# A change to a kernel

A Trainium2 kernel in Tile for eight cores. Each change is traced through the code before it is run; then its result is given, and at the end why.

## The inputs

From the reference program:

~~~python
D_MODEL = 1024
BATCH = 1
SEQ = 512
DEPTH = 1
CHUNK = 64
Q_BLOCK = 128
HEAD_DIM = 64
N_HEADS_DSA = 8
N_HEADS_SB = 8
IDX_HEADS = 8
IDX_DIM = 64
TOPK_MAX = 256
N_REL_BUCKETS = 32
REL_MAX_DIST = 128
D_FF = 2816
CONV_WIDTH = 3
LN_EPS = 1e-5
DEEPNORM_ALPHA = (2.0 * DEPTH) ** 0.25
DEEPNORM_BETA = (8.0 * DEPTH) ** -0.25
WIDTH_DSA = N_HEADS_DSA * HEAD_DIM
WIDTH_SB = N_HEADS_SB * HEAD_DIM
IN_SIZES = (WIDTH_DSA, WIDTH_DSA, WIDTH_DSA, IDX_HEADS * IDX_DIM, IDX_DIM, IDX_HEADS,
            WIDTH_SB, WIDTH_SB, WIDTH_SB, D_MODEL, D_MODEL)
N_IN = sum(IN_SIZES)
IN_OFFSETS = tuple(int(o) for o in np.cumsum(IN_SIZES)[:-1])
kernel_name = 'hybrid_dsa_stickbreak_convffn_deepnorm'
_drawn_inputs = setup_float32
def setup_float32(seed: int = 0) -> dict:
    key = jax.random.key(0)
    ks = jax.random.split(key, 16)
    f32 = jnp.float32
    nrm = lambda k, shape, scale: jax.random.normal(k, shape, f32) * scale
    return {
        'x': nrm(ks[0], (BATCH, SEQ, D_MODEL), 1.0),
        'rel_bias': nrm(ks[1], (N_REL_BUCKETS, N_HEADS_DSA), 0.5),
        'w_in': nrm(ks[2], (DEPTH, D_MODEL, N_IN), D_MODEL ** -0.5),
        'b_gates': nrm(ks[3], (DEPTH, 2, D_MODEL), 0.02),
        'w_branch_dsa': nrm(ks[4], (DEPTH, WIDTH_DSA, D_MODEL), WIDTH_DSA ** -0.5),
        'w_branch_sb': nrm(ks[5], (DEPTH, WIDTH_SB, D_MODEL), WIDTH_SB ** -0.5),
        'w_out': nrm(ks[6], (DEPTH, D_MODEL, D_MODEL), DEEPNORM_BETA * D_MODEL ** -0.5),
        'ln1_g': 1.0 + nrm(ks[7], (DEPTH, D_MODEL), 0.02),
        'ln1_b': nrm(ks[8], (DEPTH, D_MODEL), 0.02),
        'w_ffn_in': nrm(ks[9], (DEPTH, D_MODEL, 2 * D_FF), D_MODEL ** -0.5),
        'conv_w': nrm(ks[10], (DEPTH, CONV_WIDTH, D_FF), CONV_WIDTH ** -0.5),
        'conv_b': nrm(ks[11], (DEPTH, D_FF), 0.02),
        'w_ffn_out': nrm(ks[12], (DEPTH, D_FF, D_MODEL), DEEPNORM_BETA * D_FF ** -0.5),
        'ln2_g': 1.0 + nrm(ks[13], (DEPTH, D_MODEL), 0.02),
        'ln2_b': nrm(ks[14], (DEPTH, D_MODEL), 0.02),
    }
def setup_float32(seed=0):
    import zlib
    import numpy as np
    out = dict(_drawn_inputs(seed))
    spreads = {}
    factors = {'rel_bias': 2.856,
     'b_gates': 33.916,
     'ln1_g': 2.73,
     'ln1_b': 2.835,
     'conv_b': 8.0,
     'ln2_g': 7.491,
     'ln2_b': 7.867}
    for name, (base, spread) in spreads.items():
        noise = np.random.default_rng([zlib.crc32(name.encode()), seed]).standard_normal(out[name].shape)
        drawn = base * np.exp(spread * noise) if base else spread * noise
        out[name] = __import__('jax').numpy.asarray(drawn.astype(out[name].dtype))
    for name, factor in factors.items():
        out[name] = (out[name] * factor).astype(out[name].dtype)
    return out
def setup_inputs():
    return {k: jnp.asarray(v).astype(jnp.bfloat16) for k, v in setup_float32(0).items()}
~~~

## The kernel

This version passes the check below.

~~~python
import numpy as np
import ml_dtypes
import concourse.bass as bass
from concourse import mybir
from concourse.masks import make_identity
BF = mybir.dt.bfloat16
F32 = mybir.dt.float32
AF = mybir.ActivationFunctionType
ALU = mybir.AluOpType
AX = mybir.AxisListType
NEG = -1.0e30
ALPHA = 2.0 ** 0.25
EPS = 1e-5
ALL = [list(range(8))]
def input_shard_spec():
    return {}
def _bucket(rel):
    nb, max_exact = 16, 8
    side = np.where(rel > 0, nb, 0)
    n = np.abs(rel)
    nf = np.maximum(n, 1).astype(np.float32)
    large = max_exact + (
        np.log(nf / np.float32(max_exact)).astype(np.float32)
        / np.float32(np.log(128 / max_exact))
        * np.float32(nb - max_exact)
    ).astype(np.int32)
    large = np.minimum(large, nb - 1)
    return side + np.where(n < max_exact, n, large)
def _consts():
    bf = ml_dtypes.bfloat16
    p = np.arange(128)
    ident = (p[:, None] == p[None, :]).astype(np.float32)
    negtri = np.where(p[:, None] >= p[None, :], -1.0, 0.0)
    negones = np.full((128, 128), -1.0)
    diagneg = np.where(p[:, None] >= p[None, :], NEG, 0.0)
    keep = np.where(p[:, None] < p[None, :], 1.0, 0.0)
    e64 = ((p[:, None] % 64) == (p[None, :] % 64)).astype(np.float32)
    flip = (p[:, None] == (p[None, :] // 64) * 64 + 63 - p[None, :] % 64).astype(np.float32)
    cb = np.concatenate([ident, negtri, negones, diagneg, keep, e64, flip, e64 * (p[:, None] < 64), e64 * (p[:, None] >= 64)], 1).astype(bf)
    swap = (p[:, None] == (p[None, :] ^ 64)).astype(np.float32)
    cf = np.concatenate([swap, 0.5 * e64], 1).astype(np.float32)
    rel = np.arange(1024) - 511
    oh = (np.arange(32)[:, None] == _bucket(rel)[None, :]).astype(bf)
    s = np.arange(512)
    mrow = np.zeros((8, 3, 512), np.float32)
    for r in range(8):
        mrow[r, 0] = np.where(s >= 64 * (r + 1), NEG, 0.0)
        mrow[r, 1] = -(s // 16) * 16 * 2.0 ** -40
        mrow[r, 2] = -(s % 16) * 2.0 ** -40
    return cb, cf, oh, mrow.astype(bf)
def kernel(tc, ins, outs):
    nc = tc.nc
    out = outs[0][0]
    cb_np, cf_np, oh_np, mrow_np = _consts()
    cb_d = nc.inline_tensor(cb_np, name="cb_tab")
    cf_d = nc.inline_tensor(cf_np, name="cf_tab")
    oh_d = nc.inline_tensor(oh_np, name="oh_tab")
    mrow_d = nc.inline_tensor(mrow_np, name="mrow_tab")
    pid = nc.sync.partition_id()
    pida = nc.scalar.partition_id()
    x = ins["x"][0]
    w_in = ins["w_in"][0].rearrange("(a p) c -> p a c", p=128)
    with (
        tc.sbuf_pool(name="sb", bufs=1) as P,
        tc.psum_pool(name="ps", bufs=8) as PS,
        tc.tile_pool(name="dr", bufs=1, space=bass.MemoryType.DRAM) as DR,
    ):
        cnt = [0]
        def sb(shape, dt=BF, name=None, tag=None):
            cnt[0] += 1
            nm = name or f"t{cnt[0]}"
            return P.tile(shape, dt, name=nm, tag=tag or nm)
        def ps(shape, dt=F32, name=None):
            cnt[0] += 1
            return PS.tile(shape, dt, name=name or f"p{cnt[0]}", tag="ps")
        def mm(o, l, r, start, stop):
            nc.tensor.matmul(o, l, r, start=start, stop=stop)
        V, A, G, T, SY = nc.vector, nc.scalar, nc.gpsimd, nc.tensor, nc.sync
        ET = mybir.EngineType
        sched = tc.manual_schedule(engines={ET.PE, ET.Activation, ET.DVE, ET.Pool, ET.SP})
        sched.__enter__()
        xin = sb([128, 4, 1024], name="xin", tag="TA")
        for a in range(4):
            SY.dma_start(out=xin[:, a], in_=x[a * 128:(a + 1) * 128, :])
        pid = nc.sync.partition_id()
        ident = sb([128, 128], name="ident")
        make_identity(nc, ident[:])
        pidg = nc.gpsimd.partition_id()
        wkq = sb([128, 8, 136], name="wkq", tag="TJ")
        SY.dma_start(out=wkq[:, :, 64:136], in_=w_in[:, :, 2048:2120])
        SY.dma_start(out=wkq[:, :, 0:64], in_=w_in[:, :, bass.ds(pid * 64 + 1536, 64)])
        xo = sb([128, 512], name="xo")
        for h in range(2):
            SY.dma_start(out=xo[h * 64:(h + 1) * 64], in_=x[bass.ds(pid * 64, 64), h * 512:(h + 1) * 512])
        e64a = sb([128, 64], name="e64a")
        G.tensor_tensor(e64a[:], ident[:, 0:64], ident[:, 64:128], op=ALU.add)
        ones3 = sb([3, 64], name="ones3")
        G.memset(ones3[:], 1.0)
        mhalf = sb([128, 1], F32, name="mhalf")
        G.memset(mhalf[:], -0.5)
        mrow = sb([3, 512], name="mrow")
        G.dma_start(out=mrow[:], in_=mrow_d[bass.ds(pidg, 1)].rearrange("o a s -> (o a) s"))
        cf = sb([128, 2, 128], F32, name="cf")
        G.dma_start(out=cf[:], in_=cf_d[:, :].rearrange("p (a b) -> p a b", a=2))
        oh = sb([32, 576], name="oh")
        G.dma_start(out=oh[:], in_=oh_d[:, bass.ds(pidg * (-64) + 448, 576)])
        rb = sb([32, 8], name="rb")
        G.dma_start(out=rb[:], in_=ins["rel_bias"][:, :])
        wqk = {}
        for nm, off in (("q", 0), ("k", 512), ("v", 1024)):
            wqk[nm] = sb([128, 8, 2, 64], name=f"wp_{nm}")
            for j in range(2):
                SY.dma_start(out=wqk[nm][:, :, j], in_=w_in[:, :, bass.ds(pid * 64 + (off + 2120 * j), 64)])
        r1 = sb([18, 128], name="r1")
        G.dma_start(out=r1[0:8], in_=ins["ln1_g"][0].rearrange("(a p) -> a p", p=128))
        G.dma_start(out=r1[8:16], in_=ins["ln1_b"][0].rearrange("(a p) -> a p", p=128))
        G.dma_start(out=r1[16:18], in_=ins["b_gates"][0].rearrange("g (a p) -> (g a) p", p=128)[bass.ds(pidg * 2, 2), :])
        c1 = sb([4, 352], name="c1")
        G.dma_start(out=c1[0:3], in_=ins["conv_w"][0][:, bass.ds(pidg * 352, 352)])
        G.dma_start(out=c1[3:4], in_=ins["conv_b"][:, bass.ds(pidg * 352, 352)])
        us = sb([128, 3, 514], name="us", tag="TF")
        xT = sb([128, 8, 512], name="xT", tag="TC")
        kqps = ps([128, 512], name="kqps")
        def kq_mm(a):
            cs = slice(a * 128, (a + 1) * 128)
            for k in range(8):
                nc.tensor.matmul(kqps[:, cs], wkq[:, k, 0:128], xT[:, k, cs], start=k == 0, stop=k == 7)
        for a in range(4):
            pt0 = ps([128, 4, 128], BF)
            pt1 = ps([128, 4, 128], BF)
            for k in range(8):
                T.transpose((pt0, pt1)[k // 4][:, k % 4], xin[:, a, k * 128:(k + 1) * 128], ident[:])
            V.tensor_copy(xT[:, 0:4, a * 128:(a + 1) * 128], pt0[:])
            A.copy(xT[:, 4:8, a * 128:(a + 1) * 128], pt1[:])
            if a:
                kq_mm(a - 1)
        kq_mm(3)
        qiT = sb([64, 512], name="qiT", tag="TM")
        qi_ev = A.copy(qiT[:], kqps[0:64])
        cb = sb([128, 9, 128], name="cb")
        cbi = SY.dma_start(out=cb[:], in_=cb_d[:, :].rearrange("p (a b) -> p a b", a=9))
        tc.add_manual_dep(
            cbi.ins, qi_ev.ins.name,
            mybir.DependencyInfo(mybir.DependencyClass.Sync, mybir.DependencyReason.DATA),
            reason="hold",
        )
        negtri, negones, diagneg, keep, e64, flip, e64lo, e64hi = (cb[:, i] for i in range(1, 9))
        wg = sb([128, 8, 256], name="wg", tag="TF")
        SY.dma_start(out=wg[:], in_=w_in[:, :, bass.ds(pid * 256 + 3656, 256)])
        qir = sb([128, 8, 64], name="qir")
        with tc.collective(replica_groups=ALL, shared_outs=[qir[64:128]], sems=1) as cc:
            (r,) = cc.sems
            n = cc.remote_dma_broadcast_einops(qir[64:128], qiT[:].rearrange("p (s t) -> p s t", s=8), remote_sem=r, rearrange="R p S t -> S p R t")
            cc.wait_inc(r, n, acquire=[qir[64:128]])
        kiT = sb([128, 512], name="kiT", tag="TI")
        V.tensor_copy(kiT[64:128], kqps[64:128])
        pt = ps([128, 4, 2, 64], BF)
        for c in range(4):
            T.transpose(pt[:, c], xo[:, c * 128:(c + 1) * 128], ident[:])
        xoT = sb([128, 2, 4, 2, 64], name="xoT")
        for j in range(2):
            V.tensor_copy(xoT[:, :, :, j], pt[:].rearrange("p c h t -> p h c t"))
        xoTk = xoT[:].rearrange("p h c j t -> p (h c) j t")
        wps = ps([128, 8])
        for k in range(8):
            mm(wps[:], xoTk[:, k].rearrange("p j t -> p (j t)"), wkq[:, k, 128:136], k == 0, k == 7)
        wsel = sb([128, 4], F32, name="wsel")
        V.tensor_copy(wsel[0:64], wps[0:64, 0:8:2])
        V.tensor_copy(wsel[64:128], wps[64:128, 1:8:2])
        sw = sb([128, 4, 64], name="sw")
        for p in range(4):
            V.tensor_scalar(sw[:, p], e64a[:], wsel[:, p:p + 1], None, ALU.mult)
        qT = sb([128, 512], name="qT")
        pq = ps([128, 512])
        for k in range(8):
            mm(pq[:], wqk["q"][:, k].rearrange("p j c -> p (j c)"), xT[:, k], k == 0, k == 7)
        A.activation(qT[:], pq[:], AF.Copy, scale=0.125)
        rl = sb([128, 4, 512], name="rl", tag="TD")
        for p in range(4):
            dps = ps([128, 512])
            mm(dps[:], qir[64:128, 2 * p:2 * p + 2].rearrange("p h t -> p (h t)"), kiT[64:128], True, True)
            if p % 2 == 0:
                A.activation(rl[:, p], dps[:], AF.Relu)
            else:
                V.tensor_scalar(rl[:, p], dps[:], 0.0, None, ALU.max)
        scps = ps([128, 256])
        hsl = [slice(0, 64), slice(64, 128)]
        hcs = [slice(0, 256), slice(256, 512)]
        for h in range(2):
            mm(scps[hsl[h]], ones3[:], mrow[:, hcs[h]], True, False)
        for p in range(4):
            for h in range(2):
                mm(scps[hsl[h]], sw[:, p], rl[:, p, hcs[h]], False, p == 3)
        sc = sb([128, 256], F32, name="sc")
        V.tensor_copy(sc[:], scps[:])
        wk = sb([128, 256], F32, name="wkb")
        top = sb([128, 128], F32, name="top")
        src = sc
        for i in range(16):
            V.max(top[:, 8 * i:8 * i + 8], src[:])
            if i < 15:
                V.match_replace(wk[:], top[:, 8 * i:8 * i + 8], src[:], -3.0e38)
                src = wk
        vec = sb([8, 576], name="vec")
        for j in range(2):
            vps = ps([8, 288])
            mm(vps[:], rb[:], oh[:, j * 288:(j + 1) * 288], True, True)
            A.copy(vec[:, j * 288:(j + 1) * 288], vps[:])
        vecd = DR.tile([8, 576], BF, name="vecd")
        SY.dma_start(out=vecd[:], in_=vec[:])
        bias = sb([128, 4, 512], name="bias", tag="TE")
        vap = vecd[:]
        for h2 in range(2):
            SY.dma_start(
                out=bias[h2 * 64:(h2 + 1) * 64],
                in_=bass.AP(vap.tensor, h2 * 576, [[1, 64], [1152, 4], [1, 512]]),
            )
        kT = sb([128, 512], name="kT")
        pk = ps([128, 512])
        for k in range(8):
            mm(pk[:], wqk["k"][:, k].rearrange("p j c -> p (j c)"), xT[:, k], k == 0, k == 7)
        A.copy(kT[:], pk[:])
        pv = ps([128, 4, 128])
        for s in range(4):
            for k in range(8):
                mm(pv[:, s], xT[:, k, s * 128:(s + 1) * 128], wqk["v"][:, k].rearrange("p j c -> p (j c)"), k == 0, k == 7)
        va = sb([128, 4, 64], name="va")
        vs = sb([128, 4, 64], name="vs")
        A.copy(va[:], pv[:, :, 0:64])
        qr = sb([64, 8, 64], name="qr")
        ek = sb([64, 8, 512], name="ek")
        ev = sb([128, 8, 4, 64], name="ev")
        with tc.collective(replica_groups=ALL, shared_outs=[qr[:], ek[:], ev[:]], sems=1) as cc:
            (r,) = cc.sems
            n = cc.remote_dma_broadcast_einops(qr[:], qT[0:64].rearrange("p (s t) -> p s t", s=8), remote_sem=r, rearrange="R p S t -> S p R t")
            n += cc.remote_dma_broadcast_einops(ek[:], kT[0:64], remote_sem=r, repeat="R p s -> S p R s")
            n += cc.remote_dma_broadcast_einops(ev[:], va[:], remote_sem=r, repeat="R p a d -> S p R a d")
            cc.wait_inc(r, n, acquire=[qr[:], ek[:], ev[:]])
        z01 = ps([128, 512])
        z13 = ps([128, 512])
        z2 = ps([128, 256])
        zt = [z01[:], z13[:, 0:384], z2[:], z13[:, 384:512]]
        L = [sb([128, 512 - 128 * j], name=f"L{j}") for j in range(4)]
        AT = [sb([128, 512 - 128 * j], name=f"AT{j}") for j in range(4)]
        kS, qS = kT[64:128], qT[64:128]
        for j in range(4):
            nc.tensor.matmul(zt[j], kS[:, j * 128:(j + 1) * 128], qS[:, j * 128:512], start=j < 3, stop=True, skip_group_check=True)
            nc.tensor.matmul(zt[j][:, 0:128], ident[:], diagneg, start=False, stop=True, skip_group_check=True)
        for j in (3, 2, 1, 0):
            A.activation(L[j][:], zt[j], AF.Softplus)
        A.copy(vs[:], pv[:, :, 64:128])
        ptr = ps([128, 18], BF)
        T.transpose(ptr[:], r1[:], ident[0:18, 0:18])
        cols = sb([128, 18], F32, name="cols")
        A.copy(cols[:], ptr[:])
        bg = sb([128, 2], F32, name="bg")
        A.mul(bg[:], cols[:, 16:18], 0.5)
        cvc = sb([128, 3, 4], F32, name="cvc")
        ptc = ps([128, 3, 4], BF)
        for i, m in enumerate((128, 128, 96)):
            T.transpose(ptc[0:m, i], c1[:, i * 128:i * 128 + m], ident[0:4, 0:4])
        A.copy(cvc[:, 0:2], ptc[:, 0:2])
        A.copy(cvc[0:96, 2], ptc[0:96, 2])
        gt = sb([128, 2, 512], name="gt")
        for j in range(2):
            pg = ps([128, 512])
            for k in range(8):
                mm(pg[:], wg[:, k, j * 128:(j + 1) * 128], xT[:, k], k == 0, k == 7)
            A.activation(gt[:, j], pg[:], AF.Tanh, bias=bg[:, j:j + 1], scale=0.5)
        gr = sb([128, 8, 2, 64], name="gr")
        with tc.collective(replica_groups=ALL, shared_outs=[gr[:]], sems=1) as cc:
            (r,) = cc.sems
            n = cc.remote_dma_broadcast_einops(gr[:], gt[:].rearrange("p j (s t) -> p j s t", s=8), remote_sem=r, rearrange="R p j S t -> S p R j t")
            cc.wait_inc(r, n, acquire=[gr[:]])
        gta = gr[:, 0:4].rearrange("p r j t -> p (r j) t")
        gtb = sb([128, 8, 64], name="gtb")
        G.tensor_scalar(gtb[:], gr[:, 4:8].rearrange("p r j t -> p (r j) t"), 1.0, None, ALU.add)
        for j in (3, 2, 1, 0):
            for jj in range(j + 1, 4):
                o = (jj - j) * 128
                nc.tensor.matmul(zt[j][:, o:], negones, L[jj][:], start=False, stop=False, skip_group_check=True)
            nc.tensor.matmul(zt[j], negtri, L[j][:], start=False, stop=True, skip_group_check=True)
            A.activation(AT[j][:], zt[j], AF.Exp)
        yps = ps([64, 512])
        for j in range(4):
            mm(yps[:, j * 128:512], vs[:, j], AT[j][:], j == 0, j == 3)
        ysT = sb([64, 512], name="ysT", tag="TI")
        A.activation(ysT[:], yps[:], AF.Copy, scale=0.5)
        ysr = sb([64, 8, 64], name="ysr")
        with tc.collective(replica_groups=ALL, shared_outs=[ysr[:]], sems=1) as cc:
            (r,) = cc.sems
            n = cc.remote_dma_broadcast_einops(ysr[:], ysT[:].rearrange("p (s t) -> p s t", s=8), remote_sem=r, rearrange="R p S t -> S p R t")
            cc.wait_inc(r, n, acquire=[ysr[:]])
        bulk = []
        def bload(dst, src_):
            i = SY.dma_start(out=dst, in_=src_)
            if len(bulk) >= 3:
                tc.add_manual_dep(
                    i.ins, bulk[-3].ins.name,
                    mybir.DependencyInfo(mybir.DependencyClass.Sync, mybir.DependencyReason.DATA),
                    reason="pace",
                )
            bulk.append(i)
        wbs = sb([64, 8, 1024], name="wbs")
        wbs_s = ins["w_branch_sb"][0].rearrange("(h d) c -> d h c", d=64)
        for i in range(4):
            bload(wbs[:, 2 * i:2 * i + 2], wbs_s[:, 2 * i:2 * i + 2])
        wo = sb([128, 8, 1024], name="wo")
        wo_s = ins["w_out"][0].rearrange("(a p) c -> p a c", p=128)
        for i in range(8):
            bload(wo[:, i], wo_s[:, i])
        wbd = sb([128, 4, 1024], name="wbd", tag="TB")
        wbd_s = ins["w_branch_dsa"][0].rearrange("(a p) c -> p a c", p=128)
        for i in range(4):
            bload(wbd[:, i], wbd_s[:, i])
        lnb = {}
        for nm in ("ln1_g", "ln1_b", "ln2_g", "ln2_b"):
            lnb[nm] = sb([128, 512], name=nm + "r")
            ap = ins[nm][:]
            for h in range(2):
                bload(lnb[nm][h * 64:(h + 1) * 64], bass.AP(ap.tensor, h * 512, [[0, 64], [1, 512]]))
        w1 = sb([128, 8, 2, 352], name="w1")
        w1_s = ins["w_ffn_in"][0].rearrange("(a p) c -> p a c", p=128)
        for i in range(4):
            for j in range(2):
                bload(w1[:, 2 * i:2 * i + 2, j], w1_s[:, 2 * i:2 * i + 2, bass.ds(pid * 352 + 2816 * j, 352)])
        w2 = sb([128, 3, 8, 1024], name="w2")
        w2_s = ins["w_ffn_out"][0].rearrange("(r f) c -> f r c", r=8)
        for i, m in enumerate((128, 128, 96)):
            for rr in range(8):
                bload(w2[0:m, i, rr], w2_s[i * 128:i * 128 + m, rr])
        lg = [ps([128, 512], name=f"lg{p}") for p in range(4)]
        for p in range(4):
            mm(lg[p][:], flip, bias[:, p], True, False)
            for h2 in range(2):
                mm(lg[p][h2 * 64:(h2 + 1) * 64], qr[:, 2 * p + h2], ek[:, 2 * p + h2], False, False)
        pyb = ps([128, 8, 64])
        for ds in range(8):
            for h in range(8):
                mm(pyb[:, ds], wbs[:, h, ds * 128:(ds + 1) * 128], ysr[:, h], h == 0, h == 7)
        yb = sb([128, 8, 64], name="yb", tag="TH")
        A.copy(yb[:], pyb[:])
        mB = sb([128, 8, 64], name="mB")
        G.tensor_tensor(mB[:], gtb[:], yb[:], op=ALU.mult)
        b64 = sb([128, 128], name="b64")
        G.memset(b64[:], 0.0)
        for h in range(2):
            G.memset(b64[h * 64:(h + 1) * 64, h * 64:(h + 1) * 64], 0.5)
        dg = sb([128, 3, 3, 128], name="dg", tag="TJ")
        for i, m in enumerate((128, 128, 96)):
            for j in range(3):
                G.tensor_scalar(dg[0:m, i, j, 0:m], ident[0:m, 0:m], cvc[0:m, i, j:j + 1], None, ALU.mult)
        tps = ps([128, 128])
        mm(tps[:], cf[:, 0], top[:], True, True)
        cand = sb([128, 129], F32, name="cand")
        V.tensor_copy(cand[:, 127:128], top[:, 127:128])
        V.tensor_copy(cand[:, 128:129], tps[:, 127:128])
        V.tensor_tensor(cand[:, 0:127], top[:, 0:127], tps[:, 126::-1], op=ALU.min)
        thr = sb([128, 1], F32, name="thr")
        V.reduce_max(thr[:], cand[:], axis=AX.X)
        thr2 = sb([128, 1], F32, name="thr2")
        V.tensor_scalar(thr2[:], thr[:], -1.0e29, None, ALU.max)
        msk = sb([128, 256], name="msk")
        V.tensor_scalar(msk[:], sc[:], thr2[:], NEG, ALU.is_lt, ALU.mult)
        rps = ps([128, 512], name="rps")
        for k in range(8):
            for h in range(2):
                mm(rps[h * 64:(h + 1) * 64], mB[:, k], wo[:, k, h * 512:(h + 1) * 512], k == 0, False)
        nmx = sb([128, 4], F32, name="nmx")
        sm = sb([128, 4], F32, name="sm")
        rs = sb([128, 4], F32, name="rs")
        pr = sb([128, 4, 512], name="pr", tag="TD")
        pT = sb([128, 4, 4, 128], name="pT", tag="TE")
        yps2 = ps([128, 4, 64], name="yps2")
        for p in range(4):
            for h in range(2):
                mm(lg[p][:, h * 256:(h + 1) * 256], (e64lo, e64hi)[h], msk[:], False, h == 1)
        for p in range(4):
            V.tensor_reduce(nmx[:, p:p + 1], lg[p][:], AX.X, ALU.max, negate=True)
            A.activation(pr[:, p], lg[p][:], AF.Exp, bias=nmx[:, p:p + 1], accum_out=sm[:, p:p + 1])
        for p in range(4):
            ptp = ps([128, 4, 128], BF)
            for s in range(4):
                T.transpose(ptp[:, s], pr[:, p, s * 128:(s + 1) * 128], ident[:])
            V.tensor_copy(pT[:, p], ptp[:])
            for s in range(4):
                for h2 in range(2):
                    sl = slice(h2 * 64, (h2 + 1) * 64)
                    mm(yps2[sl, p], ev[:, 2 * p + h2, s], pT[:, p, s, sl], s == 0, s == 3)
        V.reciprocal(rs[:], sm[:])
        rsd = sb([128, 4, 64], name="rsd")
        for p in range(4):
            V.tensor_scalar(rsd[:, p], e64a[:], rs[:, p:p + 1], None, ALU.mult)
        bcp = ps([128, 4, 64])
        mm(bcp[:], b64[:], rsd[:], True, True)
        bc = sb([128, 4, 64], F32, name="bc")
        A.copy(bc[:], bcp[:])
        yaT = sb([128, 4, 64], name="yaT")
        V.tensor_tensor(yaT[:], yps2[:], bc[:], op=ALU.mult)
        mA = sb([128, 8, 64], name="mA")
        for q in range(2):
            pya = ps([128, 4, 64])
            for d in range(4):
                ds = 4 * q + d
                for p in range(4):
                    mm(pya[:, d], wbd[:, p, ds * 128:(ds + 1) * 128], yaT[:, p], p == 0, p == 3)
            V.scalar_tensor_tensor(mA[:, 4 * q:4 * q + 4], gta[:, 4 * q:4 * q + 4], 1.0, pya[:], ALU.add, ALU.mult)
        for k in range(8):
            for h in range(2):
                mm(rps[h * 64:(h + 1) * 64], mA[:, k], wo[:, k, h * 512:(h + 1) * 512], False, k == 7)
        def ln_stats(r_):
            st = sb([128, 6], F32)
            V.bn_stats(st[:], r_[:])
            mv = sb([128, 2], F32)
            V.bn_aggr(mv[:], st[:])
            V.scalar_tensor_tensor(mv[:, 1:2], mv[:, 0:1], mv[:, 0:1], mv[:, 1:2], ALU.mult, ALU.add)
            pm = ps([128, 2])
            mm(pm[:], cf[:, 1], mv[:], True, True)
            mu = sb([128, 2], F32)
            V.tensor_copy(mu[:], pm[:])
            tv = sb([128, 1], F32)
            V.scalar_tensor_tensor(tv[:], mu[:, 0:1], mu[:, 0:1], mu[:, 1:2], ALU.mult, ALU.subtract)
            vv = sb([128, 1], F32)
            V.tensor_scalar(vv[:], tv[:], -1.0, EPS, ALU.mult, ALU.add)
            rstd = sb([128, 1], F32)
            G.tensor_tensor(rstd[:], vv[:], mhalf[:], op=ALU.pow)
            return mu, rstd
        r_ = sb([128, 512], F32, name="rsum", tag="TG")
        V.scalar_tensor_tensor(r_[:], xo[:], ALPHA, rps[:], ALU.mult, ALU.add)
        mu, rstd = ln_stats(r_)
        xn = sb([128, 512], name="xn")
        V.tensor_scalar(xn[:], r_[:], mu[:, 0:1], rstd[:], ALU.subtract, ALU.mult)
        x1b = sb([128, 2, 4, 64], name="x1b", tag="TM")
        ptx = [ps([128, 2, 2, 64], BF), ps([128, 2, 2, 64], BF)]
        for c in range(4):
            T.transpose(ptx[c % 2][:, c // 2], xn[:, c * 128:(c + 1) * 128], ident[:])
        for h in range(2):
            for c in range(4):
                gc, bc_ = cols[:, h * 4 + c:h * 4 + c + 1], cols[:, 8 + h * 4 + c:9 + h * 4 + c]
                if c % 2:
                    A.activation(x1b[:, h, c], ptx[1][:, c // 2, h], AF.Identity, bias=bc_, scale=gc)
                else:
                    V.tensor_scalar(x1b[:, h, c], ptx[0][:, c // 2, h], gc, bc_, ALU.mult, ALU.add)
        e1t = sb([128, 2, 8, 4, 64], name="e1t", tag="TC")
        e1 = [e1t[:, h] for h in range(2)]
        with tc.collective(replica_groups=ALL, shared_outs=[e1[0], e1[1]], sems=2) as cc:
            n = [cc.remote_dma_broadcast_einops(e1[h], x1b[:, h], remote_sem=cc.sems[h], repeat="R p c t -> S p R c t") for h in range(2)]
            for h in range(2):
                cc.wait_inc(cc.sems[h], n[h], acquire=[e1[h]])
        x1r = sb([128, 512], F32, name="x1r")
        G.tensor_tensor(x1r[:], xn[:], lnb["ln1_g"][:], op=ALU.mult)
        G.tensor_tensor(x1r[:], x1r[:], lnb["ln1_b"][:], op=ALU.add)
        MS = (128, 128, 96)
        up = [ps([128, 512], name=f"up{i}") for i in range(3)]
        gp = [ps([128, 512], name=f"gp{i}") for i in range(3)]
        def ffn_in(i, h, j):
            m = MS[i]
            pp = (up, gp)[j]
            for c in range(4):
                k = h * 4 + c
                mm(pp[i][0:m], w1[:, k, j, i * 128:i * 128 + m], e1[h][:, :, c], k == 0, k == 7)
        G.memset(us[:, :, 0:2], 0.0)
        hg = sb([128, 3, 512], name="hg")
        hT = [sb([128, 512], name=f"hT{i}") for i in range(3)]
        hr = [sb([128, 8, 64], name=f"hr{i}") for i in range(3)]
        def conv(i):
            m = MS[i]
            pc = ps([128, 512])
            for j in range(3):
                mm(pc[0:m], dg[0:m, i, j, 0:m], us[0:m, i, j:j + 512], j == 0, j == 2)
            A.activation(hg[0:m, i], pc[0:m], AF.Gelu_apprx_tanh, bias=cvc[0:m, i, 3:4])
        def evac_u(i):
            V.tensor_copy(us[0:MS[i], i, 2:514], up[i][0:MS[i]])
        def mulh(i):
            m = MS[i]
            V.tensor_tensor(hT[i][0:m], hg[0:m, i], gp[i][0:m], op=ALU.mult)
        for j in range(2):
            for i in range(3):
                ffn_in(i, 0, j)
        ffn_in(0, 1, 0)
        evac_u(0)
        ffn_in(1, 1, 0)
        evac_u(1)
        conv(0)
        ffn_in(0, 1, 1)
        mulh(0)
        conv(1)
        ffn_in(2, 1, 0)
        evac_u(2)
        ffn_in(1, 1, 1)
        mulh(1)
        conv(2)
        ffn_in(2, 1, 1)
        mulh(2)
        ops_ = ps([128, 512], name="ops")
        cc_ctx = tc.collective(replica_groups=ALL, shared_outs=[h_[0:m] for h_, m in zip(hr, MS)], sems=3)
        with cc_ctx as cc:
            def send(i):
                m = MS[i]
                n = cc.remote_dma_broadcast_einops(hr[i][0:m], hT[i][0:m].rearrange("p (s t) -> p s t", s=8), remote_sem=cc.sems[i], rearrange="R p S t -> S p R t")
                return n
            n0 = send(0)
            n1 = send(1)
            n2 = send(2)
            for i, (m, n) in enumerate(zip(MS, (n0, n1, n2))):
                cc.wait_inc(cc.sems[i], n, acquire=[hr[i][0:m]])
        for i, m in enumerate(MS):
            for rr in range(8):
                for h in range(2):
                    mm(ops_[h * 64:(h + 1) * 64], hr[i][0:m, rr], w2[0:m, i, rr, h * 512:(h + 1) * 512], i == 0 and rr == 0, i == 2 and rr == 7)
        r2 = sb([128, 512], F32, name="r2")
        V.scalar_tensor_tensor(r2[:], x1r[:], ALPHA, ops_[:], ALU.mult, ALU.add)
        mu, rstd = ln_stats(r2)
        t2 = sb([128, 512], F32, name="t2", tag="TG")
        V.scalar_tensor_tensor(t2[:], r2[:], mu[:, 0:1], lnb["ln2_g"][:], ALU.subtract, ALU.mult)
        yo = sb([128, 512], name="yo", tag="TH")
        V.scalar_tensor_tensor(yo[:], t2[:], rstd[:], lnb["ln2_b"][:], ALU.mult, ALU.add)
        fin = sb([128, 8, 512], name="fin", tag="TA")
        with tc.collective(replica_groups=ALL, shared_outs=[fin[:]], sems=1) as cc:
            (r,) = cc.sems
            n = cc.remote_dma_broadcast_einops(fin[:], yo[:], remote_sem=r, repeat="R p d -> S p R d")
            cc.wait_inc(r, n, acquire=[fin[:]])
        o_v = out.rearrange("(r t) d -> t r d", r=8)
        for h in range(2):
            (SY if h == 0 else A).dma_start(out=o_v[:, :, h * 512:(h + 1) * 512], in_=fin[h * 64:(h + 1) * 64])
        sched.__exit__(None, None, None)
~~~

## The check

Each version is built for the chip and then run in the instruction-level simulator with its race detector on. The run must end, and the outputs must be finite and agree with the reference within bounds. A version can fail by a data race, a semaphore race, a deadlock, NaN or inf, wrong values, a read of memory that it has not written, or a refusal by the build. The simulator fills memory that was never written with NaN and refuses most reads of bytes that still belong to an earlier tile. Tile gives a tile its slot at its first write; tiles of one tag take their slots in the order in which the code first writes them, while other ready work may be reordered; a deadlock over slots is found when the kernel is built. The race detector takes semaphore waits and drains, with what follows from them, as order. Queue order serves between TensorE's matmuls and transposes, except in the row-tile case below; on another engine it does not order a compute instruction's write after an earlier compute instruction's read, whatever the distance. It also counts as data races, when nothing orders them, two engines on one PSUM bank and 32-partition quadrant, reads included; two matmuls from different row tiles of one tiling mode into one bank and quadrant; and two Pool instructions in which different Q7 cores both read or both write the same 16 partitions, the cores being counted from each operand's start partition. A wait on an engine's compute instruction covers its earlier compute instructions. Most reads of SBUF or PSUM bytes last written under another tensor's name are refused, padding included.

## Change 1, to the kernel above

~~~diff
--- before.py
+++ after.py
@@ -79,16 +79,26 @@
         ET = mybir.EngineType
         sched = tc.manual_schedule(engines={ET.PE, ET.Activation, ET.DVE, ET.Pool, ET.SP})
         sched.__enter__()
+        zz = sb([128, 512], name="zz")
+        V.memset(zz[:], 0.0)
+        def warm(n):
+            pw = ps([128, 512])
+            for _ in range(n):
+                mm(pw[:], zz[:, 0:128], zz[:], True, True)
         xin = sb([128, 4, 1024], name="xin", tag="TA")
-        for a in range(4):
+        wkq = sb([128, 8, 136], name="wkq", tag="TJ")
+        def xload(a):
             SY.dma_start(out=xin[:, a], in_=x[a * 128:(a + 1) * 128, :])
+        xload(0)
+        xload(1)
+        SY.dma_start(out=wkq[:, :, 64:136], in_=w_in[:, :, 2048:2120])
+        xload(2)
         pid = nc.sync.partition_id()
+        SY.dma_start(out=wkq[:, :, 0:64], in_=w_in[:, :, bass.ds(pid * 64 + 1536, 64)])
+        xload(3)
         ident = sb([128, 128], name="ident")
         make_identity(nc, ident[:])
         pidg = nc.gpsimd.partition_id()
-        wkq = sb([128, 8, 136], name="wkq", tag="TJ")
-        SY.dma_start(out=wkq[:, :, 64:136], in_=w_in[:, :, 2048:2120])
-        SY.dma_start(out=wkq[:, :, 0:64], in_=w_in[:, :, bass.ds(pid * 64 + 1536, 64)])
         xo = sb([128, 512], name="xo")
         for h in range(2):
             SY.dma_start(out=xo[h * 64:(h + 1) * 64], in_=x[bass.ds(pid * 64, 64), h * 512:(h + 1) * 512])
@@ -100,8 +110,6 @@
         G.memset(mhalf[:], -0.5)
         mrow = sb([3, 512], name="mrow")
         G.dma_start(out=mrow[:], in_=mrow_d[bass.ds(pidg, 1)].rearrange("o a s -> (o a) s"))
-        cf = sb([128, 2, 128], F32, name="cf")
-        G.dma_start(out=cf[:], in_=cf_d[:, :].rearrange("p (a b) -> p a b", a=2))
         oh = sb([32, 576], name="oh")
         G.dma_start(out=oh[:], in_=oh_d[:, bass.ds(pidg * (-64) + 448, 576)])
         rb = sb([32, 8], name="rb")
@@ -110,6 +118,8 @@
         for nm, off in (("q", 0), ("k", 512), ("v", 1024)):
             wqk[nm] = sb([128, 8, 2, 64], name=f"wp_{nm}")
             for j in range(2):
+                if nm == "v":
+                    continue
                 SY.dma_start(out=wqk[nm][:, :, j], in_=w_in[:, :, bass.ds(pid * 64 + (off + 2120 * j), 64)])
         r1 = sb([18, 128], name="r1")
         G.dma_start(out=r1[0:8], in_=ins["ln1_g"][0].rearrange("(a p) -> a p", p=128))
@@ -118,13 +128,22 @@
         c1 = sb([4, 352], name="c1")
         G.dma_start(out=c1[0:3], in_=ins["conv_w"][0][:, bass.ds(pidg * 352, 352)])
         G.dma_start(out=c1[3:4], in_=ins["conv_b"][:, bass.ds(pidg * 352, 352)])
+        cf = sb([128, 2, 128], F32, name="cf")
+        G.dma_start(out=cf[:], in_=cf_d[:, :].rearrange("p (a b) -> p a b", a=2))
         us = sb([128, 3, 514], name="us", tag="TF")
         xT = sb([128, 8, 512], name="xT", tag="TC")
         kqps = ps([128, 512], name="kqps")
+        def hold(i_, on):
+            tc.add_manual_dep(
+                i_.ins, on.ins.name,
+                mybir.DependencyInfo(mybir.DependencyClass.Sync, mybir.DependencyReason.DATA),
+                reason="hold",
+            )
         def kq_mm(a):
             cs = slice(a * 128, (a + 1) * 128)
             for k in range(8):
                 nc.tensor.matmul(kqps[:, cs], wkq[:, k, 0:128], xT[:, k, cs], start=k == 0, stop=k == 7)
+        warm(5)
         for a in range(4):
             pt0 = ps([128, 4, 128], BF)
             pt1 = ps([128, 4, 128], BF)
@@ -132,18 +151,19 @@
                 T.transpose((pt0, pt1)[k // 4][:, k % 4], xin[:, a, k * 128:(k + 1) * 128], ident[:])
             V.tensor_copy(xT[:, 0:4, a * 128:(a + 1) * 128], pt0[:])
             A.copy(xT[:, 4:8, a * 128:(a + 1) * 128], pt1[:])
-            if a:
-                kq_mm(a - 1)
+            if a == 2:
+                kq_mm(0)
+                kq_mm(1)
+        kq_mm(2)
         kq_mm(3)
         qiT = sb([64, 512], name="qiT", tag="TM")
         qi_ev = A.copy(qiT[:], kqps[0:64])
         cb = sb([128, 9, 128], name="cb")
+        for j in range(2):
+            i_ = SY.dma_start(out=wqk["v"][:, :, j], in_=w_in[:, :, bass.ds(pid * 64 + (1024 + 2120 * j), 64)])
+            if j == 0:
+                hold(i_, qi_ev)
         cbi = SY.dma_start(out=cb[:], in_=cb_d[:, :].rearrange("p (a b) -> p a b", a=9))
-        tc.add_manual_dep(
-            cbi.ins, qi_ev.ins.name,
-            mybir.DependencyInfo(mybir.DependencyClass.Sync, mybir.DependencyReason.DATA),
-            reason="hold",
-        )
         negtri, negones, diagneg, keep, e64, flip, e64lo, e64hi = (cb[:, i] for i in range(1, 9))
         wg = sb([128, 8, 256], name="wg", tag="TF")
         SY.dma_start(out=wg[:], in_=w_in[:, :, bass.ds(pid * 256 + 3656, 256)])
@@ -248,6 +268,8 @@
             nc.tensor.matmul(zt[j][:, 0:128], ident[:], diagneg, start=False, stop=True, skip_group_check=True)
         for j in (3, 2, 1, 0):
             A.activation(L[j][:], zt[j], AF.Softplus)
+        tl = sb([128, 1], name="tl")
+        A.activation(tl[:], zz[:, 0:1], AF.Exp)
         A.copy(vs[:], pv[:, :, 64:128])
         ptr = ps([128, 18], BF)
         T.transpose(ptr[:], r1[:], ident[0:18, 0:18])
@@ -292,8 +314,10 @@
             n = cc.remote_dma_broadcast_einops(ysr[:], ysT[:].rearrange("p (s t) -> p s t", s=8), remote_sem=r, rearrange="R p S t -> S p R t")
             cc.wait_inc(r, n, acquire=[ysr[:]])
         bulk = []
-        def bload(dst, src_):
+        def bload(dst, src_, on=None):
             i = SY.dma_start(out=dst, in_=src_)
+            if on is not None:
+                hold(i, on)
             if len(bulk) >= 3:
                 tc.add_manual_dep(
                     i.ins, bulk[-3].ins.name,
@@ -328,7 +352,8 @@
         w2_s = ins["w_ffn_out"][0].rearrange("(r f) c -> f r c", r=8)
         for i, m in enumerate((128, 128, 96)):
             for rr in range(8):
-                bload(w2[0:m, i, rr], w2_s[i * 128:i * 128 + m, rr])
+                if i == 0:
+                    bload(w2[0:m, i, rr], w2_s[i * 128:i * 128 + m, rr])
         lg = [ps([128, 512], name=f"lg{p}") for p in range(4)]
         for p in range(4):
             mm(lg[p][:], flip, bias[:, p], True, False)
@@ -363,12 +388,13 @@
         msk = sb([128, 256], name="msk")
         V.tensor_scalar(msk[:], sc[:], thr2[:], NEG, ALU.is_lt, ALU.mult)
         rps = ps([128, 512], name="rps")
-        for k in range(8):
+        def rps_mm(m_, k, st, sp):
             for h in range(2):
-                mm(rps[h * 64:(h + 1) * 64], mB[:, k], wo[:, k, h * 512:(h + 1) * 512], k == 0, False)
+                mm(rps[h * 64:(h + 1) * 64], m_[:, k], wo[:, k, h * 512:(h + 1) * 512], st, sp)
+        for k in range(4):
+            rps_mm(mB, k, k == 0, False)
         nmx = sb([128, 4], F32, name="nmx")
         sm = sb([128, 4], F32, name="sm")
-        rs = sb([128, 4], F32, name="rs")
         pr = sb([128, 4, 512], name="pr", tag="TD")
         pT = sb([128, 4, 4, 128], name="pT", tag="TE")
         yps2 = ps([128, 4, 64], name="yps2")
@@ -378,24 +404,28 @@
         for p in range(4):
             V.tensor_reduce(nmx[:, p:p + 1], lg[p][:], AX.X, ALU.max, negate=True)
             A.activation(pr[:, p], lg[p][:], AF.Exp, bias=nmx[:, p:p + 1], accum_out=sm[:, p:p + 1])
-        for p in range(4):
-            ptp = ps([128, 4, 128], BF)
+        for k in range(4, 8):
+            rps_mm(mB, k, False, False)
+        ptp = []
+        for p in range(4):
+            ptp.append(ps([128, 4, 128], BF))
             for s in range(4):
-                T.transpose(ptp[:, s], pr[:, p, s * 128:(s + 1) * 128], ident[:])
-            V.tensor_copy(pT[:, p], ptp[:])
+                T.transpose(ptp[p][:, s], pr[:, p, s * 128:(s + 1) * 128], ident[:])
+            V.tensor_copy(pT[:, p], ptp[p][:])
+        rsd = sb([128, 4, 64], name="rsd")
+        for p in range(4):
+            G.tensor_scalar(rsd[:, p], e64a[:], sm[:, p:p + 1], None, ALU.divide)
+        bcp = ps([128, 4, 64])
+        bc = sb([128, 4, 64], F32, name="bc")
+        yaT = sb([128, 4, 64], name="yaT")
+        for p in range(4):
             for s in range(4):
                 for h2 in range(2):
                     sl = slice(h2 * 64, (h2 + 1) * 64)
                     mm(yps2[sl, p], ev[:, 2 * p + h2, s], pT[:, p, s, sl], s == 0, s == 3)
-        V.reciprocal(rs[:], sm[:])
-        rsd = sb([128, 4, 64], name="rsd")
-        for p in range(4):
-            V.tensor_scalar(rsd[:, p], e64a[:], rs[:, p:p + 1], None, ALU.mult)
-        bcp = ps([128, 4, 64])
-        mm(bcp[:], b64[:], rsd[:], True, True)
-        bc = sb([128, 4, 64], F32, name="bc")
-        A.copy(bc[:], bcp[:])
-        yaT = sb([128, 4, 64], name="yaT")
+            if p == 2:
+                mm(bcp[:], b64[:], rsd[:], True, True)
+                A.copy(bc[:], bcp[:])
         V.tensor_tensor(yaT[:], yps2[:], bc[:], op=ALU.mult)
         mA = sb([128, 8, 64], name="mA")
         for q in range(2):
@@ -408,12 +438,14 @@
         for k in range(8):
             for h in range(2):
                 mm(rps[h * 64:(h + 1) * 64], mA[:, k], wo[:, k, h * 512:(h + 1) * 512], False, k == 7)
-        def ln_stats(r_):
+        def ln_stats(r_, nw=0):
             st = sb([128, 6], F32)
             V.bn_stats(st[:], r_[:])
             mv = sb([128, 2], F32)
             V.bn_aggr(mv[:], st[:])
             V.scalar_tensor_tensor(mv[:, 1:2], mv[:, 0:1], mv[:, 0:1], mv[:, 1:2], ALU.mult, ALU.add)
+            if nw:
+                warm(nw)
             pm = ps([128, 2])
             mm(pm[:], cf[:, 1], mv[:], True, True)
             mu = sb([128, 2], F32)
@@ -427,13 +459,15 @@
             return mu, rstd
         r_ = sb([128, 512], F32, name="rsum", tag="TG")
         V.scalar_tensor_tensor(r_[:], xo[:], ALPHA, rps[:], ALU.mult, ALU.add)
-        mu, rstd = ln_stats(r_)
+        mu, rstd = ln_stats(r_, 6)
+        warm(6)
         xn = sb([128, 512], name="xn")
         V.tensor_scalar(xn[:], r_[:], mu[:, 0:1], rstd[:], ALU.subtract, ALU.mult)
         x1b = sb([128, 2, 4, 64], name="x1b", tag="TM")
         ptx = [ps([128, 2, 2, 64], BF), ps([128, 2, 2, 64], BF)]
         for c in range(4):
             T.transpose(ptx[c % 2][:, c // 2], xn[:, c * 128:(c + 1) * 128], ident[:])
+        warm(12)
         for h in range(2):
             for c in range(4):
                 gc, bc_ = cols[:, h * 4 + c:h * 4 + c + 1], cols[:, 8 + h * 4 + c:9 + h * 4 + c]
@@ -453,16 +487,18 @@
         MS = (128, 128, 96)
         up = [ps([128, 512], name=f"up{i}") for i in range(3)]
         gp = [ps([128, 512], name=f"gp{i}") for i in range(3)]
+        last_mm = [None]
         def ffn_in(i, h, j):
             m = MS[i]
             pp = (up, gp)[j]
             for c in range(4):
                 k = h * 4 + c
-                mm(pp[i][0:m], w1[:, k, j, i * 128:i * 128 + m], e1[h][:, :, c], k == 0, k == 7)
+                last_mm[0] = nc.tensor.matmul(pp[i][0:m], w1[:, k, j, i * 128:i * 128 + m], e1[h][:, :, c], start=k == 0, stop=k == 7)
         G.memset(us[:, :, 0:2], 0.0)
         hg = sb([128, 3, 512], name="hg")
         hT = [sb([128, 512], name=f"hT{i}") for i in range(3)]
         hr = [sb([128, 8, 64], name=f"hr{i}") for i in range(3)]
+        A.activation(tl[:], zz[:, 0:1], AF.Gelu_apprx_tanh)
         def conv(i):
             m = MS[i]
             pc = ps([128, 512])
@@ -477,6 +513,10 @@
         for j in range(2):
             for i in range(3):
                 ffn_in(i, 0, j)
+                if i == 0 and j == 0:
+                    for i2, m in ((1, 128), (2, 96)):
+                        for rr in range(8):
+                            bload(w2[0:m, i2, rr], w2_s[i2 * 128:i2 * 128 + m, rr], last_mm[0] if rr == 0 and i2 == 1 else None)
         ffn_in(0, 1, 0)
         evac_u(0)
         ffn_in(1, 1, 0)
~~~

### Trace

1. The hunks in order:
- `zz`, [128,512] bf16, memset on Vector; `warm(n)`, a fresh "ps" tile with n full matmuls; SP loads of `xin` and `wkq` interleaved.
- `cf` load moved down the Pool queue.
- the "v" weights skipped in their loop.
- `hold`; `warm(5)`; `kq_mm` regrouped after a==2.
- "v" loads after `qi_ev`, the first held on it; the explicit hold of `cb` dropped.
- `tl` and an Exp on `zz`.
- `bload` gains `on`; only `w2` block 0 stays in the bulk loop.
- `rps` mB groups split 4+4; `rs` removed.
- `ptp` becomes a list of its four tiles; `rsd` by a Pool divide; the `bcp` matmul and copy inside the p loop.
- `ln_stats(r_, 6)`, `warm(6)`, `warm(12)`.
- `last_mm`, a Gelu into `tl`, `w2` blocks 1 and 2 issued inside the FFN loop.

2. New SBUF space. Growth is `zz` 1024 B and `tl` (32 after padding), less `rs` 32. The total is close, so it is added in bytes, 32 B granules, one slot per tag.
- TA 8192, zz 1024, TJ 2304, ident 256, xo 1024, e64a and ones3 256, mhalf 32, mrow 1024, oh 1152, rb 32, wp 6144, r1 256, c1 704, cf 1024: 23424.
- TF 4096, TC 8192, TM 1024, cb 2304, qir 1024, TI 1024, xoT 2048, wsel 32, sw 512, qT 1024: 44704.
- TD 4096, sc and wkb 2048, top 512, vec 1152, TE 4096, kT 1024, va and vs 1024, qr 1024, ek 8192, ev 4096, L and AT 5120: 77088.
- tl 32, cols 96, bg 32, cvc 64, gt and gr 4096, gtb and ysr 2048, wbs and wo 32768, wbd 8192, lnb 4096, w1 11264, w2 49152: 188928.
- TH, mB, b64 2304, cand 544, thr pair 64, msk 512, nmx and sm 64, rsd 512, bc 1024, yaT 512, mA 1024, TG 2048, two `ln_stats` 384, xn 1024, x1r 2048, hg, hT and hr 9216, r2 2048: 212256.
The Trainium skill's SBUF page gives about 208 KiB usable, 212992 B. The sum fits with some hundreds of bytes to spare, which is tight but positive; a further builder reserve is not in the printed lines.

3. Does `zz` hold data before its readers? `V.memset(zz[:], 0.0)` writes all 128x512 under that name before `warm(5)` and the two `tl` activations. Tile orders PE and ACT behind it. `tl` is written twice on ACT and never read, so no unwritten byte is involved.

4. PSUM slots at the start, eight of one bank each. First writes: pw, pt0/pt1 for a=0, 1, 2 (tiles 2 to 7), then `kqps` at a==2 (tile 8), then pt0 and pt1 for a=3, needing tiles 9 and 10. Tile 9 can take pw's slot, free after five matmuls without readers; tile 10 takes pt0 of a=0, freed by the Vector copy. Neither release depends on a later PE instruction. `pw` is [128,512] fp32, 2048 B: one bank.

5. `kq_mm` regrouped: is a column group started while another is open? Columns 0:128 run k=0..7, then 128:256, then after the loop 256:384 and 384:512. Each start clears the bank's bits, but the preceding groups are complete and their data stays. The xT slices read were copied at a=0 and 1 for the first two, and at a=2 and 3 for the others. The group finishing order is unchanged.

6. SP queue at the start. `wkq` columns 64:136 and 0:64 are both written before `kq_mm(0)`, and `pid` already exists at the top. Could the hold of the "v" load close a cycle? It waits on `qi_ev`, whose inputs are `xin`, `wkq` and `ident`; the SP loads stand earlier in the queue and `ident` is on Pool. Nothing later on SP feeds them. `cb` lost its own hold but it has a fresh slot, and its readers are tracked, so no protection goes with that line. Both j halves of "v" are written before `pv` reads them.

7. Attention section slots. `lg0..3` and `rps` hold five; `pyb` and `tps` are released by `yb` and `cand`. The mB split gives k=0 start, then k=1..3, 4..7 with start False, then mA with stop at 7: a single group per half, h on separate quadrants. `ptp[0..2]` make eight, `ptp[3]` needs a slot: `lg[0]` is freed by its Exp, which depends on mask matmuls and a Vector reduce issued earlier. Next first writes are `yps2` (p=0) and `bcp` (p=2), fed by the other `lg` and `ptp` releases. On Vector the four reductions stand before the `pT` copies, so no inversion appears.

8. Is `yps2` disturbed? Its groups keep the order p, s, h2; at p==2 `bcp` goes to another bank. Within p, h2=0 and 1 use quadrants 0-1 and 2-3, so starts do not clear each other's bits. `yaT` reads after p=3. Closed.

9. The Pool divide: `G.tensor_scalar(rsd[:, p], e64a[:], sm[:, p:p+1], None, ALU.divide)`. All operands are SBUF and start at partition 0, so each Q7 core stays on its 16 partitions. `sm[:, p]` comes from the Exp's `accum_out` on ACT, waited across engines. e64a is 0 or 1, and `sm` contains the exponential of the row maximum, so it is near 1 or more: no zero divisor. The value 1/sm rounded to bf16 equals the old product up to rounding. `b64` is memset earlier.

10. `warm` in the LN part: `warm(6)` before `pm` takes one slot, after `rps` is read into `r_`; `warm(12)` follows the `ptx` transposes with two slots live. Do they share a bank with `ptx` being read by ACT and Vector? Live tiles have distinct banks, so no collision. `up` and `gp` then need six slots; everything older drains without them.

11. Late `w2`: at i=0, j=0 `last_mm[0]` is the matmul with k=3 of `up0`. SP waits for it, and it needs `w1` (earlier on SP) and `e1[0]` (an earlier collective). The sixteen loads write `w2[0:128,1]` and `w2[0:96,2]`, exactly the rows the output matmuls read as `[0:m, i, rr]`. The pacing looks at `bulk[-3]`, always an earlier SP load. The engine that carries the collective's waits is not printed, but every one of those needed by this matmul precedes it in the code.

12. Moved `cf`: its first reader is `tps`, far later; the DMA still writes all of [128,2,128]. The Pool queue before it waits on nothing from `cf`.

13. Weighing: no certain fault was found. The riskiest new demand is SBUF, closed by the remainder of some hundreds of bytes; the riskiest new access is Pool's read of `sm`, closed by the ACT-to-Pool wait on `accum_out`. The forecast is a pass, with a small remainder for a build refusal.

Verdict before the run: it passes the check (chance of passing: 84 in 100).

### Result

The version was refused by the build.

~~~text
AssertionError: tensor_scalar on nc.gpsimd: op0=divide and op1=bypass must each be one of bypass, add, subtract, mult, max, min, is_equal, is_gt, is_ge, is_le, is_lt, the Pool engine's TENSOR_SCALAR op set (neuron-cc: NCC_IXCG966 "Instruction engine check failed (Pool)"; a bit-vector op pair is a Vector-engine-only form there, NCC_IBIR766). not_equal and the bit-vector ops run on nc.vector.tensor_scalar; divide, pow, mod and abs_max on neither engine's tensor_scalar
~~~

## Trying a fix

The message refuses `tensor_scalar` on `nc.gpsimd` with op0=divide, op1=bypass: the Pool set it lists has mult but no divide, and Vector's `tensor_scalar` has no divide either. The line is `G.tensor_scalar(rsd[:, p], e64a[:], sm[:, p:p + 1], None, ALU.divide)`, which change 1 put in place of `V.reciprocal(rs[:], sm[:])` and a Vector multiply. Step 9 weighed operands and values, not the opcode. The other printed Pool `tensor_scalar` calls use add or mult, and the Pool `pow` is a `tensor_tensor`, unchanged from the passing version. A repair must supply 1/sm by a legal instruction. One `V.reciprocal` over the four columns of `sm` does so, in the form that passed before, and the four products stay on Pool with mult. `rs` must therefore exist again.

~~~diff
--- before.py
+++ after.py
@@ -413,7 +413,9 @@
                 T.transpose(ptp[p][:, s], pr[:, p, s * 128:(s + 1) * 128], ident[:])
             V.tensor_copy(pT[:, p], ptp[p][:])
+        rs = sb([128, 4], F32, name="rs")
+        V.reciprocal(rs[:], sm[:])
         rsd = sb([128, 4, 64], name="rsd")
         for p in range(4):
-            G.tensor_scalar(rsd[:, p], e64a[:], sm[:, p:p + 1], None, ALU.divide)
+            G.tensor_scalar(rsd[:, p], e64a[:], rs[:, p:p + 1], None, ALU.mult)
         bcp = ps([128, 4, 64])
         bc = sb([128, 4, 64], F32, name="bc")
~~~

Pool now runs mult with an fp32 pointer scalar, the form `dg` already uses. The reciprocal follows the four `pT` copies on Vector; its inputs come from Exps that precede those copies, so no cycle forms. `rs` adds 32 B, taking the trace's total to 212288 B, against about 208 KiB. The refusal came while the kernel was being traced, so slots, space and races of the rest are still untested; that is the main remaining risk. Chance of passing: 83 in 100.

The patched version passed the check.

The pass confirms that the refused opcode was this version's only fault under the check; the patched version was not run on a chip. It cures the fault and keeps the four products on Pool, but gives up the Vector queue free of the reciprocal. "`rs` must therefore exist again" is too strong: `V.reciprocal` could write over `sm`, whose only later reader is `rsd`. The total of 212288 B was not measured; the run shows only that the tiles fit.

## Why change 1 failed

The rule is the one in the build's message: on Pool, op0 and op1 of `tensor_scalar` must each be in a listed set, and divide is in neither Pool's set nor Vector's. The message names no operand. Before the change, the division was a separate Vector reciprocal, and the per-partition step that followed was a plain product, so these lines met the rule. The order between the Exps, the divisor and `rsd` played no part in the refusal.

On a chip. The build refuses this version, so no program exists and nothing reaches a chip.

The trace in hindsight. Step 9 went wrong. It tested memory, start partition, ordering and zero divisors, and took the opcode for granted. The printed kernel gave a hint, though not the rule: its Pool `tensor_scalar` calls, for `gtb` and `dg`, use add and mult, the Pool pow for `rstd` goes through `G.tensor_tensor`, and the softmax divisor went through `V.reciprocal`. Step 13 then named the Pool read of `sm` as the riskiest access, for its wait and not for its op.

Step 2 counted the removal of `rs` as 32 B saved. The patched version restores it and builds, so the space suffices with it too.

To carry over. When a change moves arithmetic into a `tensor_scalar` or changes its engine, check both ALU ops against the set of that instruction on that engine, as well as the operands. Divide, pow, mod and abs_max are outside the set on Pool and on Vector alike, though `tensor_tensor` on Pool takes pow in this kernel.
